# A change to a kernel

A Trainium2 kernel in Tile. Each change is traced through the code before it is run; then its result is given, and at the end why.

## The inputs

From the reference program:

~~~python
D_MODEL = 1024
BATCH = 1
SEQ = 512
DEPTH = 2
GROUP_W = D_MODEL // 2
HEAD_DIM = 64
N_HEADS = GROUP_W // HEAD_DIM
D_MIX = 3 * GROUP_W
NORM_EPS = 1e-6
DECAY_LORA = 64
ICL_LORA = 64
RWKV_IN = 3 * GROUP_W + DECAY_LORA + ICL_LORA
GN_EPS = 64e-5
CONV_W = 4
LRU_C = 8.0
Q_LORA = D_MODEL // 4
KV_LORA = D_MODEL // 8
QK_NOPE = 64
QK_ROPE = 32
V_DIM = HEAD_DIM
ROPE_BASE = 10000.0
Q_BLOCK = 128
SPLITS = (RWKV_IN, GROUP_W, GROUP_W, GROUP_W, Q_LORA, KV_LORA, QK_ROPE, GROUP_W)
D_IN = RWKV_IN + GROUP_W + GROUP_W + GROUP_W + Q_LORA + KV_LORA + QK_ROPE + GROUP_W
kernel_name = "hybrid_rwkv7_rglru_mla_heads"
~~~

The reference program's inputs, by name, type and shape:

~~~text
x: float32 [1, 512, 1024]
ln_g: float32 [2, 1024]
w_in: float32 [2, 1024, 4128]
rwkv_mu: float32 [2, 1664]
rwkv_w0: float32 [2, 512]
rwkv_w2: float32 [2, 64, 512]
rwkv_a0: float32 [2, 512]
rwkv_a2: float32 [2, 64, 512]
rwkv_k_k: float32 [2, 512]
rwkv_k_a: float32 [2, 512]
rwkv_r_k: float32 [2, 8, 64]
rwkv_lnx_g: float32 [2, 512]
rwkv_lnx_b: float32 [2, 512]
lru_conv_w: float32 [2, 4, 512]
lru_conv_b: float32 [2, 512]
lru_ga_w: float32 [2, 8, 64, 64]
lru_ga_b: float32 [2, 512]
lru_gx_w: float32 [2, 8, 64, 64]
lru_gx_b: float32 [2, 512]
lru_lam: float32 [2, 512]
lru_out_g: float32 [2, 512]
mla_q_norm_g: float32 [2, 256]
mla_w_uq: float32 [2, 256, 768]
mla_kv_norm_g: float32 [2, 128]
mla_w_ukv: float32 [2, 128, 1024]
mla_out_g: float32 [2, 512]
w_out: float32 [2, 1536, 1024]
final_g: float32 [1024]
~~~

## The kernel

This version passes the check below. Parts that the changes do not touch are left out, as marked.

~~~python
from contextlib import ExitStack
import concourse.bass as bass
import concourse.tile as tile
from concourse import mybir
from concourse._compat import with_exitstack
F32 = mybir.dt.float32
F32R = mybir.dt.float32r
BF16 = mybir.dt.bfloat16
I32 = mybir.dt.int32
AF = mybir.ActivationFunctionType
ALU = mybir.AluOpType
AX = mybir.AxisListType
PSUM = bass.MemoryType.PSUM
T = 512
D = 1024
DEPTH = 2
NH = 8
EPS = 1e-6
GN_EPS = 64e-5
LAT = 416
NEG = -1e30
EH = 0.6065306597126334
_VEC = [
# ... lines 24 to 26 left out
VO = {}
# ... lines 28 to 31 left out
NV = _o
_CST = [("ident", 128), ("amask", 128), ("cen", 128)]
CO = {}
# ... lines 35 to 38 left out
NCST = _o
@with_exitstack
def body(ctx, tc, x, wc, wl, wo, w2a2, gagx, wuq, wukv, vec, ln_g, fin_g, cst, out, depth=DEPTH):
    nc = tc.nc
    V, A, G = nc.vector, nc.scalar, nc.gpsimd
    P1 = ctx.enter_context(tc.tile_pool(name="p1", bufs=1))
    SB = ctx.enter_context(tc.tile_pool(name="sb", bufs=1))
    PS = ctx.enter_context(tc.tile_pool(name="ps", bufs=1, space=PSUM))
    DR = ctx.enter_context(tc.tile_pool(name="dr", bufs=1, space=bass.MemoryType.DRAM))
    cnt = [0]
    QS, QH = "sssssussussu", "sssus,ssssu,uuu,u sssus,ssssu,uuu,u sssus,ssssu,uuu,u u,uuu,uu,uuuuuuuu"
    BN = (2, 2, 0, 0)
    ORD1 = "M0 L0 L1 C0 M1 C1 P0 L2 O0 M2 U1 O1 C2 U2 P1 L3 M3 C3 U0 P2 O2"
    ORD2 = "G0 U3 G1 P3 G2 Z0 Z1 O3 G3 X0 f4 Z2 f0 f1 J0 f2 J1 K0 f3 V0 K1 V1 f5 V2 V3"
    ORD3 = "B0 H0 H1 H2 H3 A3 H4 H5 H6 H7 N0 A2 B1 g0 g1 R0 t0 t6 t1 t2 t4 Y0 t5 t3 t7 T0 g2 g3 T1"
    LO = "0ig12uw3yvcm"
    Q1 = "aoooottttaaaooookvvqvkqvkqkqqqqq"
    WA, WB, WC, WD = 4, 2, 2, 5
    def tl(tag, shape, dt=F32, bufs=1):
        cnt[0] += 1
        return SB.tile(list(shape), dt, tag=tag, name=f"{tag}_{cnt[0]}", bufs=bufs)
    def g2(shape=(128, 512)):
        return tl("g2", shape, F32, bufs=11)
    def c2(shape=(128, 512), dt=F32):
        return tl("c2", shape, dt, bufs=7)
    def c4(shape, dt=F32):
        return tl("c4", shape, dt, bufs=10)
    def c8(shape):
        return tl("c8", shape, F32, bufs=1)
    def am(shape):
        return tl("am", shape, F32, bufs=2)
    def sm(shape):
        return tl("sm", shape, F32, bufs=24)
    def ps(shape=(128, 512)):
        cnt[0] += 1
        return PS.tile(list(shape), F32, tag="ps", name=f"ps_{cnt[0]}", bufs=2)
    def ck(shape=(128, 512)):
        cnt[0] += 1
        return PS.tile(list(shape), F32, tag="ck", name=f"ck_{cnt[0]}", bufs=2)
    def acc(shape=(128, 512)):
        cnt[0] += 1
        return PS.tile(list(shape), F32, tag="acc", name=f"acc_{cnt[0]}", bufs=4)
    def spill():
        cnt[0] += 1
        return DR.tile([128, 512], F32, name=f"dr_{cnt[0]}")
    last = [None]
    cur = [None]
    SETS = {"S": "sigmoid_and_others", "E": "natural_log_exp_and_others", "Q": "sqrt_and_others"}
    NOSYNC = mybir.DependencyInfo(mybir.DependencyClass.NoSync, mybir.DependencyReason.DATA)
    def chained(ins):
        ins = getattr(ins, "ins", ins)
        if last[0] is not None:
            tc.add_manual_dep(ins, last[0].name, NOSYNC, reason="table order")
        last[0] = ins
    PE = nc.tensor
    def act(out, in_, func, **kw):
        st = {AF.Sigmoid: "S", AF.Tanh: "S", AF.Sqrt: "Q"}.get(func, "E")
        if cur[0] != st:
            chained(A.preload_act_table_set(SETS[st]))
            cur[0] = st
        chained(A.activation(out=out, in_=in_, func=func, **kw))
    def copy(out, in_, **kw):
        i = A.activation(out=out, in_=in_, func=AF.Copy, **kw)
        return getattr(i, "ins", i)
    C = P1.tile([128, NCST], F32, name="C")
    xv = x.rearrange("(n p) d -> p n d", p=128)
    hsrc = {(tt, n): xv[:, tt, n * 512:(n + 1) * 512] for tt in range(4) for n in range(2)}
    h, hss, hg, xn = {}, {}, {}, {}
    def norm_gains(g):
        gb = c4([128, D])
        nc.sync.dma_start(out=gb, in_=g.partition_broadcast(128))
        return gb
    def x_load(tt):
        h[tt] = c4([128, D])
        for n in range(2):
            nc.sync.dma_start(out=h[tt][:, n * 512:(n + 1) * 512], in_=hsrc[tt, n])
    vecs = P1.tile([128, DEPTH, NV], F32, name="vecs")
    cmk = g2([128, 2, 128])
    raws, gb0 = {}, c4([128, D])
    def raw_weights(j, hf):
        raws[j, hf] = tl("wr", [128, 512], F32, bufs=3)
        nc.sync.dma_start(out=raws[j, hf], in_=wc[0, j, :, 4 * hf:4 * hf + 4, :].rearrange("p k c -> p (k c)"))
    loads = {
        "i": lambda: nc.sync.dma_start(out=C[:, 0:128], in_=cst[:, 0:128]),
        "v": lambda: nc.sync.dma_start(out=vecs, in_=vec),
        "c": lambda: nc.sync.dma_start(out=C[:, 128:NCST], in_=cst[:, 128:NCST]),
        "g": lambda: nc.sync.dma_start(out=gb0, in_=ln_g[0].partition_broadcast(128)),
        "m": lambda: nc.sync.dma_start(out=cmk, in_=cst[:, NCST + 1280:NCST + 1536].rearrange("p (a b) -> p a b", a=2)),
        "u": lambda: raw_weights(12, 0),
        "w": lambda: raw_weights(12, 1),
# ... lines 129 to 132 left out
    def cc(n):
        return C[:, CO[n][0]:CO[n][1]]
    ident, amask, cen = cc("ident"), cc("amask"), cc("cen")
    bones = P1.tile([128, 128], F32R, name="bones")
    cmask = P1.tile([128, 128], F32, name="cmask")
    ones2 = P1.tile([128, 2], F32, name="ones2")
    G.memset(ones2, 1.0)
    smask = P1.tile([128, 8, 64], F32, name="smask")
    G.memset(smask, 1.0)
    G.memset(smask[:, :, 0:1], 0.0)
    omu = P1.tile([128, DEPTH, 13], F32, name="omu")
    def rsqrt(ms, shape, tag=None):
        y, t = [tl(tag, shape, bufs=2) if tag else sm(shape) for _ in range(2)]
        V.tensor_scalar(out=y.bitcast(I32), in0=ms.bitcast(I32), scalar1=1, scalar2=None, op0=ALU.logical_shift_right)
        V.tensor_scalar(out=y.bitcast(I32), in0=y.bitcast(I32), scalar1=-1.0, scalar2=float(0x5F3759DF), op0=ALU.mult, op1=ALU.add)
        for _ in range(3):
            V.tensor_tensor(out=t, in0=y, in1=y, op=ALU.mult)
            V.scalar_tensor_tensor(out=t, in0=t, scalar=-0.5, in1=ms, op0=ALU.mult, op1=ALU.mult)
            V.scalar_tensor_tensor(out=y, in0=t, scalar=1.5, in1=y, op0=ALU.add, op1=ALU.mult)
        return y
    def f(ap):
        return ap.bitcast(F32)
    def split(src, H, L, eng_l=None):
        copy(H, src)
        return (eng_l or V).tensor_tensor(out=L, in0=src, in1=f(H), op=ALU.subtract)
    behind, hc = [], {}
    wn = [0]
    wmod = [4]
    def weights(src, n=512, raw=None):
        if raw is None:
            raw = tl("wr", [128, n], F32, bufs=3)
            nc.sync.dma_start(out=raw, in_=src)
        H = tl("wH", [128, n], F32R, bufs=4)
        L = tl("wL", [128, n], F32R, bufs=4)
        wn[0] += 1
        i = copy(H, raw)
        if behind:
            tc.add_manual_dep(i, behind.pop(0).name, NOSYNC, reason="issue order")
        (V if wn[0] % wmod[0] == 0 else G).tensor_tensor(out=L, in0=raw, in1=f(H), op=ALU.subtract)
        return H, L
    def mm3(o, a, b, start, stop):
        PE.matmul(o, a[0], b[0], start=start, stop=False)
        PE.matmul(o, a[0], b[1], start=False, stop=False)
        PE.matmul(o, a[1], b[0], start=False, stop=stop)
    def h_half(tt, n):
        if n == 0:
            hss[tt] = sm([128, 2])
        junk = g2()
        A.activation(out=junk, in_=h[tt][:, n * 512:(n + 1) * 512], func=AF.Square, scale=1.0 / 32.0, accum_out=hss[tt][:, n:n + 1])
    def h_rstd(tt):
        ms = sm([128, 1])
        V.scalar_tensor_tensor(out=ms, in0=hss[tt][:, 0:1], scalar=EPS, in1=hss[tt][:, 1:2], op0=ALU.add, op1=ALU.add)
        return rsqrt_ln(ms, [128, 1])
    def rsqrt_ln(ms, shape):
        y, t = sm(shape), sm(shape)
        act(y, ms, AF.Ln)
        act(y, y, AF.Exp, scale=-0.5)
        V.tensor_tensor(out=t, in0=y, in1=y, op=ALU.mult)
        V.scalar_tensor_tensor(out=t, in0=t, scalar=-0.5, in1=ms, op0=ALU.mult, op1=ALU.mult)
        V.scalar_tensor_tensor(out=y, in0=t, scalar=1.5, in1=y, op0=ALU.add, op1=ALU.mult)
        return y
    sp8 = P1.tile([128, DEPTH, 4], F32, name="sp8")
    nsp8 = P1.tile([128, DEPTH, 4], F32, name="nsp8")
# ... lines 196 to 198 left out
        V.scalar_tensor_tensor(out=l0, in0=lam, scalar=-1.0, in1=lam, op0=ALU.mult, op1=ALU.min)
        act(l1, l0, AF.Exp)
        V.tensor_scalar(out=l2, in0=l1, scalar1=2.0, scalar2=None, op0=ALU.add)
        V.reciprocal(out=l3, in_=l2)
        V.tensor_tensor(out=l1, in0=l1, in1=l3, op=ALU.mult)
        V.tensor_tensor(out=l2, in0=l1, in1=l1, op=ALU.mult)
        V.tensor_scalar(out=l3, in0=l2, scalar1=1.0 / 17.0, scalar2=1.0 / 15.0, op0=ALU.mult, op1=ALU.add)
# ... lines 206 to 208 left out
        V.tensor_tensor(out=l3, in0=l3, in1=l1, op=ALU.mult)
        V.tensor_scalar(out=l0, in0=lam, scalar1=-1.0, scalar2=0.0, op0=ALU.mult, op1=ALU.max)
        V.scalar_tensor_tensor(out=l0, in0=l3, scalar=2.0, in1=l0, op0=ALU.mult, op1=ALU.add)
        V.tensor_scalar(out=sp8, in0=l0, scalar1=8.0, scalar2=None, op0=ALU.mult)
        V.tensor_scalar(out=nsp8, in0=l0, scalar1=-8.0, scalar2=None, op0=ALU.mult)
    def norm_start(l, gb):
        xn[l] = (tl("xH", [128, 8, T], F32R), tl("xL", [128, 8, T], F32R), gb)
    def norm_gain(l, tt, n):
        hg[tt, n] = g2()
        (G, V)[n].tensor_tensor(out=hg[tt, n], in0=h[tt][:, n * 512:(n + 1) * 512], in1=xn[l][2][:, n * 512:(n + 1) * 512], op=ALU.mult)
# ... lines 219 to 238 left out
    def final_tile(tt):
        rs = h_rstd(tt)
        for n in range(2):
            y = hg[tt, n]
            if n:
                V.tensor_scalar(out=y, in0=y, scalar1=rs, scalar2=None, op0=ALU.mult)
            else:
                copy(y, y, scale=rs)
            (nc.sync, nc.scalar)[n].dma_start(out=ov[:, tt, n * 512:(n + 1) * 512], in_=y)
    def one_layer(l):
        def vc(n, j):
            o = VO[n] + j
            return vecs[:, l, o:o + 1]
        xH, xL, _ = xn[l]
        def xk(k):
            return xH[:, k, :], xL[:, k, :]
        def proj(j, halves=False):
            if halves:
                o = acc()
                W = [weights(wc[l, j, :, 4 * hf:4 * hf + 4, :].rearrange("p k c -> p (k c)"), raw=raws.pop((j, hf), None)) for hf in range(2)]
# ... lines 259 to 269 left out
        def proj_parts(j):
            o = acc()
            def part(hf):
                H, L = weights(wc[l, j, :, 4 * hf:4 * hf + 4, :].rearrange("p k c -> p (k c)"))
                for k in range(4):
                    s = slice(k * 128, (k + 1) * 128)
                    kk = 4 * hf + k
                    mm3(o, (H[:, s], L[:, s]), xk(kk), kk == 0, kk == 7)
            return o, [lambda: part(0), lambda: part(1)]
        def gate_raw(j, o=None):
            o = o or proj(j)
            z = g2()
            copy(z, o)
            return z
        def silu(z):
            s = g2()
            act(s, z, AF.Sigmoid)
            G.tensor_tensor(out=z, in0=z, in1=s, op=ALU.mult)
            return z
        def gate(j, o=None):
            return silu(gate_raw(j, o))
        def token_sums(sq):
            o = ck([128, 8])
            for tt in range(4):
                PE.matmul(o[:, 2 * tt:2 * tt + 2], sq[:, tt * 128:(tt + 1) * 128], ones2, start=True, stop=True)
            return o
        def mix_rstd(s, root=rsqrt):
            ms = sm([128, 8])
            V.tensor_scalar(out=ms, in0=s, scalar1=1.0 / 512.0, scalar2=EPS, op0=ALU.mult, op1=ALU.add)
            return root(ms, [128, 8])
        def ysplit(y, eng=None):
            t = c4([128, 2, T], F32R)
            split(y, t[:, 0, :], t[:, 1, :], eng or V)
            return t
        def out_steps(m, y):
            W, os = {}, {}
            def step(n, tt, k):
                if tt == 0 and k == 0:
                    W[n] = [weights(wo[l, m, n, :, i, :]) for i in range(4)]
                if k == 0:
                    os[n, tt] = tl("hp", [128, 512], bufs=3), acc()
                    nc.sync.dma_start(out=os[n, tt][0], in_=hsrc[tt, n])
                hp, o = os[n, tt]
                c = slice(tt * 128, (tt + 1) * 128)
                mm3(o, (y[k][:, 0, c], y[k][:, 1, c]), W[n][k], k == 0, k == 3)
                if k == 3:
                    V.tensor_tensor(out=hp, in0=o, in1=hp, op=ALU.add)
                    hd = spill()
                    nc.sync.dma_start(out=hd, in_=hp)
                    hsrc[tt, n] = hd
            return [lambda n=n, tt=tt, k=k: step(n, tt, k) for n in range(2) for tt in range(4) for k in range(4)]
        def out_parts(m, y, rs):
            os = {}
            def part(n, k):
                if k == 0:
                    for tt in range(4):
                        os[tt] = tl("hp", [128, 512], bufs=3), acc()
                        nc.sync.dma_start(out=os[tt][0], in_=hsrc[tt, n])
                W = weights(wo[l, m, n, :, k, :])
                for tt in range(4):
                    c = slice(tt * 128, (tt + 1) * 128)
                    mm3(os[tt][1], (y[k][:, 0, c], y[k][:, 1, c]), W, k == 0, k == 3)
                for tt in range(4) if k == 3 else ():
                    hp, o = os[tt]
                    V.scalar_tensor_tensor(out=hp, in0=o, scalar=rs[:, 2 * tt:2 * tt + 1], in1=hp, op0=ALU.mult, op1=ALU.add)
                    hd = spill()
                    nc.sync.dma_start(out=hd, in_=hp)
                    hsrc[tt, n] = hd
            return [lambda n=n, k=k: part(n, k) for n in range(2) for k in range(4)]
        def out_proj(m, y, rs, final):
# ... lines 340 to 344 left out
            for n in range(2):
                hps, os = {}, {}
                def start(tt):
                    hps[tt] = tl("hp", [128, 512], bufs=3)
                    nc.sync.dma_start(out=hps[tt], in_=hsrc[tt, n])
                    os[tt] = acc()
                def mm(tt, k, W):
                    c = slice(tt * 128, (tt + 1) * 128)
                    mm3(os[tt], (y[k][:, 0, c], y[k][:, 1, c]), W, k == 0, k == 3)
                def finish(tt):
                    o, hp = os[tt], hps[tt]
                    if final and n == 0:
                        h[tt] = c4([128, D])
                    hv = h[tt][:, n * 512:(n + 1) * 512] if final else hp
                    if rs is None:
# ... lines 360 to 362 left out
                    if not final or l + 1 < depth:
                        hd = spill()
                        nc.sync.dma_start(out=hd, in_=hv)
                        hsrc[tt, n] = hd
                    if final:
# ... lines 368 to 371 left out
                if final and n == 1:
                    W = [weights(wo[l, m, n, :, k, :]) for k in range(4)]
# ... lines 374 to 378 left out
                else:
                    for tt in range(4):
                        start(tt)
                    for k in range(4):
                        W = weights(wo[l, m, n, :, k, :])
                        for tt in range(4):
                            mm(tt, k, W)
                        if k == 1 and callable(rs):
                            rs = rs()
                    for tt in range(4):
                        finish(tt)
        wmod[0] = WD
        def mixed(j, halves=False):
            o = proj(j, halves)
            pd = tl("hp", [128, T + 1], bufs=3)
            G.memset(pd[:, 0:1], 0.0)
            copy(pd[:, 1:T + 1], o, scale=vc("mu", j))
            m = g2()
            V.scalar_tensor_tensor(out=m, in0=o, scalar=omu[:, l, j:j + 1], in1=pd[:, 0:T], op0=ALU.mult, op1=ALU.add)
            return m
        w2, wa, wlo = c4([128, 2, T], F32R), c4([128, 2, T], F32R), c4([128, T], F32R)
        lo, hi = slice(0, 64), slice(64, 128)
        for i, rr in enumerate((lo, hi)):
            wf = g2()
            nc.sync.dma_start(out=wf, in_=w2a2[l, i])
            copy(w2[:, i, :], wf)
            G.tensor_tensor(out=wlo[rr], in0=wf[rr], in1=f(w2[rr, i, :]), op=ALU.subtract)
        m = mixed(12, True)
        act(m[lo], m[lo], AF.Tanh)
        for i, (rr, ro) in enumerate(((lo, hi), (hi, lo))):
            split(m[rr], wa[rr, i, :], wa[ro, i, :])
        AM = [am([128, 32, 128]) for _ in range(2)]
        UV = tl("UV", [128, 4, 8, 128])
        PC = tl("PC", [128, 4, 8], bufs=2)
        BT, AR, bonus = [], [], []
        def head_sums(s):
            H, L = c2(dt=F32R), c2(dt=F32R)
            split(s, H, L)
            o = ps()
            PE.matmul(o, bones, H, start=True, stop=False)
            PE.matmul(o, bones, L, start=False, stop=True)
            return o
        def ch8(ap):
            return ap.rearrange("p (c s) -> p c s", c=8)
        def ch42(ap, par):
            return ap.rearrange("p (c e s) -> p c e s", c=4, e=2)[:, :, par, :]
        sig, mix = {}, {}
        def low_rank(p):
            c = slice(p * 128, (p + 1) * 128)
            for i, (n, rr) in enumerate((("w0", lo), ("a0", hi))):
                o = ps()
                PE.matmul(o, w2[:, i, c], wa[:, i, :], start=True, stop=False)
                PE.matmul(o, wlo[rr, c], wa[rr, i, :], start=False, stop=True)
                s = g2()
                act(s, o, AF.Sigmoid, bias=vc(n, p))
                sig[n, p] = s
        def mixes(p):
            mix[p] = mixed(p, p == 0), mixed(4 + p), mixed(8 + p)
        def chain(p):
            r, k, v = mix[p]
            cl, a = sig["w0", p], sig["a0", p]
            V.tensor_tensor_scan(out=cl, data0=smask.rearrange("p c s -> p (c s)"), data1=cl, initial=0.0, op0=ALU.mult, op1=ALU.add)
            pw = g2([128, 8, 65])
            G.memset(pw[:, :, 0:1], 1.0)
            act(pw[:, :, 1:65], ch8(cl), AF.Exp, scale=-EH)
            Q = cl
            act(Q, cl, AF.Exp, scale=EH)
            sq = c2()
            A.activation(out=sq, in_=k, func=AF.Square, scale=vc("k_k", p))
            o = head_sums(sq)
            V.tensor_scalar(out=sq, in0=o, scalar1=1e-24, scalar2=None, op0=ALU.max)
            y, t = g2(), c2()
            act(y, sq, AF.Ln, scale=65536.0)
            act(y, y, AF.Exp, scale=-0.5)
# ... lines 453 to 456 left out
            V.scalar_tensor_tensor(out=kk, in0=k, scalar=vc("k_k", p), in1=y, op0=ALU.mult, op1=ALU.mult)
            ar = c4([128, 2, T])
            V.scalar_tensor_tensor(out=ch8(ar[:, 0, :]), in0=ch8(kk), scalar=-256.0, in1=pw[:, :, 0:64], op0=ALU.mult, op1=ALU.mult)
            b = kk
            V.scalar_tensor_tensor(out=b, in0=kk, scalar=256.0, in1=a, op0=ALU.mult, op1=ALU.mult)
            V.tensor_scalar(out=a, in0=a, scalar1=1.0, scalar2=vc("k_a", p), op0=ALU.subtract, op1=ALU.mult)
            V.scalar_tensor_tensor(out=k, in0=a, scalar=1.0, in1=k, op0=ALU.add, op1=ALU.mult)
            G.tensor_tensor(out=ch8(ar[:, 1, :]), in0=ch8(r), in1=pw[:, :, 1:65], op=ALU.mult)
            copy(PC[:, p, :], pw[:, :, 64])
            bk = c4([128, 8, 2, 64])
            for par in range(2):
                G.tensor_tensor(out=bk[:, par::2, par, :], in0=ch42(b, par), in1=ch42(Q, par), op=ALU.mult)
                G.tensor_tensor(out=bk[:, par::2, 1 - par, :], in0=ch42(k, par), in1=ch42(Q, par), op=ALU.mult)
            AR.append(ar)
            mix[p] += (bk,)
        def bonus_term(p):
            r, k, v, _ = mix[p]
            bo = r
            V.scalar_tensor_tensor(out=bo, in0=r, scalar=vc("r_k", p), in1=k, op0=ALU.mult, op1=ALU.mult)
            o = head_sums(bo)
            V.tensor_tensor(out=bo, in0=o, in1=v, op=ALU.mult)
            A.activation(out=bo, in_=bo, func=AF.Identity, bias=vc("lnx_b", p))
            bd = spill()
            nc.sync.dma_start(out=bd, in_=bo)
            bonus.append(bd)
        def products(p):
            ar, bk = AR[p], mix[p][3]
            for par in range(2):
                for e in range(2):
                    rr = slice(e * 64, (e + 1) * 64)
                    o = ps([128, 4, 128])
                    for cp in range(4):
                        ch = 2 * cp + par
                        PE.matmul(o[:, cp, :].rearrange("p (x s) -> p x s", x=2), bk[rr, ch, :, :].rearrange("p x s -> p (x s)"),
                                  ar[rr, :, ch * 64:(ch + 1) * 64], start=True, stop=True)
                    V.tensor_tensor(out=AM[par][:, p * 8 + e * 4:p * 8 + e * 4 + 4, :], in0=o,
                                    in1=amask.unsqueeze(1).to_broadcast([128, 4, 128]), op=ALU.mult)
            bt = c4([128, 8, 128])
            for j in range(2):
                o = ps()
                for i in range(4):
                    PE.transpose(o[:, i * 128:(i + 1) * 128], bk[:, 4 * j + i, :, :].rearrange("p x s -> p (x s)"), ident)
                copy(bt[:, 4 * j:4 * j + 4, :].rearrange("p a b -> p (a b)"), o)
            BT.append(bt)
        def values(p):
            v = mix[p][2]
            o = ps([128, 4, 128])
            for cp in range(4):
                PE.matmul(o[64:128, cp, :], v[:, (2 * cp) * 64:(2 * cp + 1) * 64], cen, start=True, stop=True)
                PE.matmul(o[0:64, cp, :], v[:, (2 * cp + 1) * 64:(2 * cp + 2) * 64], cen, start=True, stop=True)
            copy(UV[64:128, p, 0::2, :], o[64:128])
            copy(UV[0:64, p, 1::2, :], o[0:64])
        gza = []
        steps = {"L": low_rank, "M": mixes, "C": chain, "O": bonus_term, "P": products, "U": values}
        def run(order):
            for s in order.split():
                steps[s[0]](int(s[1]))
        run(ORD1)
        if l == 0:
            decay_rates()
        wmod[0] = WA
        gza = []
        def gate_a(p):
            z = gate(13 + p)
            zd = spill()
            nc.sync.dma_start(out=zd, in_=z)
            gza.append(zd)
        steps["G"] = gate_a
        gz = []
        steps["Z"] = lambda j: gz.append(gate(21 + j))
        yb = []
        stb = {}
        gw = tl("w2", [128, 2, 4, 64])
        nc.sync.dma_start(out=gw, in_=gagx[l])
        st = {}
        def lru_a(*js, o=None):
            for j in js:
                o = o or proj(17 + j)
                ub = g2([128, T + 3])
                G.memset(ub[:, 0:3], 0.0)
                copy(ub[:, 3:], o)
                xc = g2()
                A.activation(out=xc, in_=o, func=AF.Identity, scale=vc("cw", 12 + j), bias=vc("cb", j))
                for t in range(3):
                    V.scalar_tensor_tensor(out=xc, in0=ub[:, t:t + T], scalar=vc("cw", 4 * t + j), in1=xc, op0=ALU.mult, op1=ALU.add)
                gt = []
                for w in range(2):
                    o = ps()
                    for e in range(2):
                        hr = slice(64 * e, 64 * e + 64)
                        PE.matmul(o[hr, :], gw[hr, w, j, :], xc[hr, :], start=True, stop=True)
                    s = g2()
                    act(s, o, AF.Sigmoid, bias=vc("gx_b" if w else "ga_b", j))
                    gt.append(s)
                G.tensor_tensor(out=gt[1], in0=gt[1], in1=xc, op=ALU.mult)
                th = g2()
                act(th, gt[0], AF.Tanh, scale=sp8[:, l, j:j + 1])
                st[j] = (gt[0], gt[1], th)
                o = None
        def lru_b(*js):
            for j in js:
                a, bx, th = st[j]
                act(a, a, AF.Exp, scale=nsp8[:, l, j:j + 1])
                a2 = g2()
                G.tensor_tensor(out=a2, in0=a, in1=a, op=ALU.mult)
                V.scalar_tensor_tensor(out=a2, in0=a2, scalar=1.0, in1=th, op0=ALU.add, op1=ALU.mult)
                V.tensor_scalar(out=a2, in0=a2, scalar1=1.0e-34, scalar2=None, op0=ALU.max)
                st[j] += (a2,)
            for j in js:
# ... lines 566 to 571 left out
                if j == 0:
                    stb[0] = tl("sqn", [128, T])
                    A.activation(out=stb[0], in_=hs, func=AF.Square)
                else:
# ... lines 576 to 580 left out
        def substitute():
            X = c4([128, 32, 32])
            for q in range(4):
                par, blk = q // 2, q % 2
                rows = slice(32 * q, 32 * q + 32)
                V.transpose(out=X[rows].rearrange("p t s -> p (t s)"), in_=AM[par][rows, :, blk * 32:(blk + 1) * 32].rearrange("p s t -> p t s"))
            tm = tl("xt", [128, 240])
            for k in range(1, 31):
                n = 31 - k
# ... lines 590 to 593 left out
            V.memset(X.rearrange("p t s -> p (t s)")[:, 0:1024:33], 1.0)
            X1 = inv["X1"] = c4([128, 32, 32])
            V.transpose(out=X1.rearrange("p s y -> p (s y)"), in_=X.rearrange("p t s -> p s t"))
            TT = inv["T"] = c8([128, 32, 64])
            for q in range(4):
                par, blk = q // 2, q % 2
                rows = slice(32 * q, 32 * q + 32)
                if blk == 1:
                    G.memset(TT[rows, :, 0:32], 0.0)
                V.transpose(out=TT[rows, :, blk * 32:(blk + 1) * 32].rearrange("p s t -> p t s"), in_=X[rows].rearrange("p t s -> p (t s)"))
        def corner_left(hf):
            go = ck([128, 16, 32])
            for i in range(16):
                for par in range(2):
                    r0 = slice(64 * par, 64 * par + 32)
                    r1 = slice(64 * par + 32, 64 * par + 64)
                    sy = 16 * hf + i
                    PE.matmul(go[r1, i, :], AM[par][r0, sy, 32:64], inv["X1"][r0, :, sy], start=True, stop=True)
            gs = inv[hf] = c2([128, 16, 32])
            for par in range(2):
                r1 = slice(64 * par + 32, 64 * par + 64)
                copy(gs[r1], go[r1])
        def corner_right(hf):
            xo, TT = ck([128, 16, 32]), inv["T"]
            for i in range(16):
                for par in range(2):
                    r0 = slice(64 * par, 64 * par + 32)
                    r1 = slice(64 * par + 32, 64 * par + 64)
                    PE.matmul(xo[r0, i, :], inv[hf][r1, i, :], TT[r1, 16 * hf + i, 32:64], start=True, stop=True)
            for par in range(2):
                r0 = slice(64 * par, 64 * par + 32)
                copy(TT[r0, 16 * hf:16 * hf + 16, 32:64], xo[r0])
        R0 = []
        def a_values(p):
            wmod[0] = WB
            if p == 0:
                R0.extend(c4([128, 4, 4, 64]) for _ in range(2))
            o = ck([128, 8, 64])
            for e in range(2):
                for cp in range(4):
                    for par in range(2):
                        kr_ = slice(64 * (1 - par), 64 * (1 - par) + 64)
                        ur = slice(64 * par, 64 * par + 64)
                        PE.matmul(o[ur, e * 4 + cp, :], AM[par][kr_, p * 8 + e * 4 + cp, 0:64], UV[kr_, p, 2 * cp + par, e * 64:(e + 1) * 64],
                                  start=True, stop=True)
            for e in range(2):
                copy(R0[e][:, p, :, :], o[:, 4 * e:4 * e + 4, :])
        PX = {}
        def fill(n):
            if n % 2 == 0:
                PX[n // 2] = proj_parts((24, 17, 18)[n // 2])
            PX[n // 2][1][n % 2]()
            if n == 1:
                gz.append(gate(24, PX[0][0]))
            elif n % 2:
                lru_a(n // 2 - 1, o=PX[n // 2][0])
        steps.update({"X": lambda _: substitute(), "J": corner_left, "K": corner_right, "V": a_values, "f": fill})
        yts = []
        vr = tl("vr", [128, 4, 4, 2])
        S = [None] * 8
        def chunk(ch):
            cp, par = ch // 2, ch % 2
            ur = slice(64 * par, 64 * par + 64)
            rt = None
            if ch:
                rt = c2([128, 2, 4, 64])
                uo = [ck([128, 4, 64]) for _ in range(2)]
                for p in range(4):
                    for e in range(2):
                        hr = slice(64 * e, 64 * e + 64)
                        PE.matmul(uo[e][ur, p, :], AR[p][hr, 0, ch * 64:(ch + 1) * 64], S[ch][hr, p, :], start=True, stop=True)
                for e in range(2):
# ... lines 666 to 708 left out
        def group_norm():
            V.tensor_scalar(out=vr, in0=vr, scalar1=1.0 / 64.0, scalar2=GN_EPS, op0=ALU.mult, op1=ALU.add)
            rs = rsqrt(vr, [128, 4, 4, 2], "vr2")
            for cp in range(4):
                V.tensor_tensor(out=yts[cp], in0=yts[cp], in1=rs[:, cp].unsqueeze(3).to_broadcast([128, 4, 2, 64]), op=ALU.mult)
        lat, ln_t, gzc = {}, {}, []
        misc = {}
        def lat_products(kk):
            wmod[0] = WC
            if kk == 0:
                lat.update((tt, acc([128, LAT])) for tt in range(4))
                ktab = misc["k"] = tl("xt", [128, 2, 4, 32])
                nc.sync.dma_start(out=ktab, in_=cst[:, NCST + 1024:NCST + 1280].rearrange("p (e n c) -> p e n c", e=2, n=4))
            W = weights(wl[l, :, kk, :], LAT)
            for tt in range(4):
                c = slice(tt * 128, (tt + 1) * 128)
                mm3(lat[tt], (xH[:, kk, c], xL[:, kk, c]), W, kk == 0, kk == 7)
# ... lines 726 to 751 left out
        def b_sums(_):
            misc["rsb"] = mix_rstd(token_sums(stb[0]))
        def b_split(_):
            yb[:] = [ysplit(y) for y in yb]
# ... lines 756 to 759 left out
        rsb = misc["rsb"]
        qtab = c4([128, 2, T])
        nc.sync.dma_start(out=qtab, in_=cst[:, NCST:NCST + 1024].rearrange("p (e t) -> p e t", e=2))
        latT = {}
        def lat_step(s):
            p = ps()
            if s == 3:
                for tt in range(4):
                    PE.transpose(p[0:64, tt * 128:(tt + 1) * 128], ln_t[tt][:, 384:448], ident)
                latT[3] = p
                return
            for tt in range(4):
                PE.transpose(p[:, tt * 128:(tt + 1) * 128], ln_t[tt][:, s * 128:(s + 1) * 128], ident)
            H, L = (lambda t: (t[:, 0, :], t[:, 1, :]))(c4([128, 2, T], F32R))
            gv = vc("qn_g", s) if s < 2 else vc("kvn_g", 0)
            copy(H, p, scale=gv)
            V.scalar_tensor_tensor(out=L, in0=p, scalar=gv, in1=f(H), op0=ALU.mult, op1=ALU.subtract)
            latT[s] = H, L
        ya = []
        def ya_step(p):
            bo, zz = g2(), g2()
            nc.sync.dma_start(out=bo, in_=bonus[p])
            nc.sync.dma_start(out=zz, in_=gza[p])
            G.tensor_tensor(out=bo, in0=bo, in1=zz, op=ALU.mult)
            o = ps()
            for cp in range(4):
                PE.transpose(o[:, cp * 128:(cp + 1) * 128], yts[cp][:, p, :, :].rearrange("p a b -> p (a b)"), ident)
            V.scalar_tensor_tensor(out=zz, in0=o, scalar=vc("lnx_g", p), in1=zz, op0=ALU.mult, op1=ALU.mult)
            V.tensor_tensor(out=zz, in0=zz, in1=bo, op=ALU.add)
            ya.append(ysplit(zz))
        op1 = out_parts(1, yb, rsb)
        WW = {}
        seqs = {"t": [lambda s=s: lat_step(s) for s in range(4)], "a": [lambda p=p: ya_step(p) for p in range(4)], "o": op1}
        K2 = am([128, 4, 2, T])
        def key_step(p):
# ... lines 795 to 798 left out
            s = slice(p * 128, (p + 1) * 128)
            mm3(o, (WK[0][:, s], WK[1][:, s]), latT[2], True, True)
            copy(K2[0:64, p, 0, :], o[0:64, :])
            copy(K2[64:128, p, 1, :], o[64:128, :])
            if p == 0:
                copy(K2[64:128, 0, 0, :], kr[0:64, :])
                copy(K2[0:64, 0, 1, :], kr[0:64, :])
            else:
                V.tensor_copy(out=K2[64:128, p, 0, :], in_=K2[64:128, 0, 0, :])
                V.tensor_copy(out=K2[0:64, p, 1, :], in_=K2[0:64, 0, 1, :])
        uvt = tl("UV", [128, 2, 2048])
        Vt = uvt[:, 0, :].rearrange("p (t h i) -> p t h i", t=4, h=8)
        PT = uvt[:, 1, :].rearrange("p (k t) -> p k t", k=4)
        def value_step(tt):
            if tt == 0:
                WW["v"] = weights(wukv[l, :, 512:1024])
            WV = WW["v"]
            c = slice(tt * 128, (tt + 1) * 128)
            o = ps()
            mm3(o, (latT[2][0][:, c], latT[2][1][:, c]), WV, True, True)
            copy(Vt[:, tt, :, :].rearrange("p h i -> p (h i)"), o)
        qT = am([128, 8, T])
        def query_step(h):
            hh, i = h // 4, h % 4
            if i == 0:
                WW["q"] = [weights(wuq[l, hh, :, k, :]) for k in range(2)]
            WQ = WW["q"]
            o = acc()
            s = slice(i * 128, (i + 1) * 128)
            for k in range(2):
                mm3(o, (WQ[k][0][:, s], WQ[k][1][:, s]), latT[k], k == 0, k == 1)
            V.tensor_tensor(out=qT[:, h, :], in0=o, in1=qtab[:, i % 2, :], op=ALU.mult)
# ... lines 831 to 834 left out
        yc = []
        stc = tl("sqn", [128, T])
        Pm = {}
        def score_steps(p):
# ... lines 839 to 843 left out
            P = {}
# ... lines 845 to 849 left out
            def step(e, qt):
                n, i = (qt + 1) * 128, 4 * e + qt
                hd = 2 * p + e
                o = acc()
                PE.matmul(o[:, 0:n], qT[:, hd, qt * 128:n], K2[:, p, e, 0:n], start=True, stop=True)
                V.tensor_tensor(out=o[:, qt * 128:n], in0=o[:, qt * 128:n], in1=cmask, op=ALU.add)
                V.tensor_reduce(out=nm[:, i:i + 1], in_=o[:, 0:n], axis=AX.X, op=ALU.max, negate=True)
                pm = P[e, qt]
                act(pm[:, 0:n], o[:, 0:n], AF.Exp, bias=nm[:, i:i + 1], accum_out=su[:, i:i + 1])
                rc = sm([128, 1])
                V.reciprocal(out=rc, in_=su[:, i:i + 1])
                V.tensor_scalar(out=pm[:, 0:n], in0=pm[:, 0:n], scalar1=rc, scalar2=None, op0=ALU.mult)
            return [lambda e=e, qt=qt: step(e, qt) for qt in range(4) for e in range(2)]
        def heads(p, fill):
            ot = ck()
            for kt in range(4):
                n = (4 - kt) * 128
                pts = []
                for e in range(2):
                    o = ps()
                    for qt in range(kt, 4):
                        PE.transpose(o[:, (qt - kt) * 128:(qt - kt + 1) * 128], Pm[p][e, qt][:, kt * 128:(kt + 1) * 128], ident)
                    pt = PT[:, 2 * (kt % 2) + e, :]
                    copy(pt[:, 0:n], o[:, 0:n])
                    pts.append(pt)
                fill[kt]()
                for e in range(2):
                    PE.matmul(ot[e * 64:(e + 1) * 64, kt * 128:T], Vt[:, kt, 2 * p + e, :], pts[e][:, 0:n], start=(kt == 0), stop=(kt == 3))
            if p == 0:
                A.activation(out=stc, in_=ot, func=AF.Square)
            else:
                sq = g2()
                A.activation(out=sq, in_=ot, func=AF.Square)
                G.tensor_tensor(out=stc, in0=stc, in1=sq, op=ALU.add)
            y = g2()
            V.scalar_tensor_tensor(out=y, in0=ot, scalar=vc("mla_g", p), in1=gzc[p], op0=ALU.mult, op1=ALU.mult)
            yc.append(y)
        units = out_steps(0, ya)
        ahead = []
        def emit(s):
            for t in s:
                q = ahead if t == "s" else units
                if q:
                    q.pop(0)()
        ahead += score_steps(0)
        emit(QS)
        for p, s in enumerate(QH.split(" ")):
            emit("s" * len(ahead))
            if p < 3:
                ahead += score_steps(p + 1)
            heads(p, [lambda t=t: emit(t) for t in s.split(",")])
        emit("u" * 32)
        out_proj(2, [ysplit(y) for y in yc], lambda: mix_rstd(token_sums(stc), rsqrt_ln), True)
    norm_start(0, gb0)
    for tt in range(4):
# ... lines 905 to 908 left out
        if tt == 3:
            with tc.issue_after(getattr(last_v, "ins", last_v)):
                V.tensor_scalar(out=omu, in0=vecs[:, :, 0:13], scalar1=-1.0, scalar2=1.0, op0=ALU.mult, op1=ALU.add)
                V.tensor_copy(out=bones, in_=cmk[:, 1, :])
# ... lines 913 to 915 left out
def _constants():
    import numpy as np
    f32 = np.float32
    p = np.arange(128)
    ident = np.eye(128, dtype=f32)
    bones = (p[:, None] // 64 == p[None, :] // 64).astype(f32)
    s = p[:, None] % 64
    t = p[None, :] % 64
    amask = np.where(p[None, :] < 64, s < t, s <= t).astype(f32)
    cmask = np.where(p[None, :] <= p[:, None], 0.0, NEG).astype(f32)
    inv = (f32(10000.0) ** (-np.arange(16, dtype=f32) * f32(2.0) / f32(32.0))).astype(f32)
    ang = np.arange(T, dtype=f32)[:, None] * inv[None, :]
    cos, sin = np.cos(ang).astype(f32), np.sin(ang).astype(f32)
    c2, s2 = np.concatenate([cos, cos], 1), np.concatenate([-sin, sin], 1)
    sc = f32(96.0 ** -0.5)
    qt = np.empty((128, 2, T), f32)
    qt[0:64, 0] = sc
    qt[64:96, 0] = c2.T * sc
    qt[96:128, 0] = s2.T * sc
    qt[64:128, 1] = sc
    qt[0:32, 1] = c2.T * sc
    qt[32:64, 1] = s2.T * sc
    kc = c2.reshape(4, 128, 32).transpose(1, 0, 2).reshape(128, 128)
    ks = s2.reshape(4, 128, 32).transpose(1, 0, 2).reshape(128, 128)
    parts = {"ident": ident, "amask": amask, "cen": ident - bones / f32(64.0)}
    return np.ascontiguousarray(np.concatenate([parts[n] for n, _ in _CST] + [qt.reshape(128, 1024), kc, ks, cmask, bones], axis=1))
def _layout(i):
    import numpy as np
    i = {k: np.asarray(v) for k, v in i.items()}
    w = i["w_in"]
    L = DEPTH
    cols = np.concatenate([np.arange(0, 1664), np.arange(1664, 3200), np.arange(3616, 4128)])
    wc = w[:, :, cols].reshape(L, 8, 128, 29, 128).transpose(0, 3, 2, 1, 4)
    lc = np.arange(3200, 3616)
    wl = w[:, :, lc].reshape(L, 8, 128, LAT).transpose(0, 2, 1, 3)
    wo = i["w_out"].reshape(L, 3, 4, 128, 2, 512).transpose(0, 1, 4, 3, 2, 5)
    w2a2 = np.stack([np.concatenate([i[n], i[n]], axis=1) for n in ("rwkv_w2", "rwkv_a2")], axis=1)
    gg = np.stack([i["lru_ga_w"], i["lru_gx_w"]], axis=1).reshape(L, 2, 4, 128, 64).transpose(0, 3, 1, 2, 4)
    uq = i["mla_w_uq"].reshape(L, 2, 128, 8, 96)
    hc = []
    for h in range(8):
        n, r = np.arange(64), np.arange(64, 96)
        sw = np.concatenate([r[16:], r[:16]])
        o = np.concatenate([n, r, sw]) if h % 2 == 0 else np.concatenate([r, sw, n])
        hc.append(uq[:, :, :, h, :][..., o])
    uq = np.stack(hc, axis=3).reshape(L, 2, 128, 2, 4, 128).transpose(0, 3, 2, 1, 4, 5).reshape(L, 2, 128, 2, 512)
    ukv = i["mla_w_ukv"].reshape(L, 128, 8, 128)
    ukv = np.concatenate([ukv[..., :64].reshape(L, 128, 512), ukv[..., 64:].reshape(L, 128, 512)], axis=2)
    def ch(a, n):
        return a.reshape(L, n, 128).transpose(2, 0, 1)
    vs = {
        "mu": ch(i["rwkv_mu"], 13), "w0": ch(i["rwkv_w0"], 4), "a0": ch(i["rwkv_a0"], 4), "k_k": ch(i["rwkv_k_k"], 4),
        "k_a": ch(i["rwkv_k_a"], 4), "r_k": ch(i["rwkv_r_k"].reshape(L, 512), 4), "lnx_g": ch(i["rwkv_lnx_g"], 4),
        "lnx_b": ch(i["rwkv_lnx_b"], 4), "cw": ch(i["lru_conv_w"].reshape(L, 2048), 16), "cb": ch(i["lru_conv_b"], 4),
        "ga_b": ch(i["lru_ga_b"], 4), "gx_b": ch(i["lru_gx_b"], 4), "lam": ch(i["lru_lam"], 4), "out_g": ch(i["lru_out_g"], 4),
        "mla_g": ch(i["mla_out_g"], 4), "qn_g": ch(i["mla_q_norm_g"], 2), "kvn_g": ch(i["mla_kv_norm_g"], 1), "ln_g": ch(i["ln_g"], 8),
    }
    vec = np.concatenate([vs[n] for n, _ in _VEC], axis=2)
    arrays = {
        "x": i["x"][0], "wc": wc, "wl": wl, "wo": wo, "w2a2": w2a2, "gagx": gg, "wuq": uq, "wukv": ukv, "vec": vec,
        "ln_g": i["ln_g"], "fin_g": i["final_g"], "cst": _constants(),
    }
    return {k: np.ascontiguousarray(v) for k, v in arrays.items()}
_ORDER = ["x", "wc", "wl", "wo", "w2a2", "gagx", "wuq", "wukv", "vec", "ln_g", "fin_g", "cst"]
def kernel(**inputs):
    import numpy as _np
    import concourse.bacc as _bacc
    import concourse.tile as _tile
    from concourse import mybir as _mybir
    from concourse.bass_utils import run_bass_kernel_spmd as _run
    nc = _bacc.Bacc("TRN2", target_bir_lowering=False, num_devices=1)
    lay = _layout(inputs)
    arrays, args = {}, []
    for name in _ORDER:
        a = lay[name]
        arrays[f"in_{name}_dram"] = a
        args.append(nc.dram_tensor(f"in_{name}_dram", a.shape, _mybir.dt.from_np(a.dtype), kind="ExternalInput").ap())
    args.append(nc.dram_tensor("out_0_dram", (T, D), F32, kind="ExternalOutput").ap())
    with _tile.TileContext(nc) as tc:
        body(tc, *args)
    r = _run(nc, [arrays], core_ids=[0])
    return r.results[0]["out_0_dram"].reshape(1, T, D)
~~~

## The check

Each version is built for the chip and then run in the instruction-level simulator with its race detector on. The run must end, and the outputs must be finite and agree with the reference within bounds. A version can fail by a data race, a semaphore race, a deadlock, NaN or inf, wrong values, a read of memory that it has not written, or a refusal by the build. The simulator fills memory that was never written with NaN and refuses most reads of bytes that still belong to an earlier tile. Tile gives a tile its slot at its first write; tiles of one tag take their slots in the order in which the code first writes them, while other ready work may be reordered; a deadlock over slots is found when the kernel is built. The race detector takes semaphore waits and drains, with what follows from them, as order. Queue order serves between TensorE's matmuls and transposes, except in the row-tile case below; on another engine it does not order a compute instruction's write after an earlier compute instruction's read, whatever the distance. It also counts as data races, when nothing orders them, two engines on one PSUM bank and 32-partition quadrant, reads included; two matmuls from different row tiles of one tiling mode into one bank and quadrant; and two Pool instructions in which different Q7 cores both read or both write the same 16 partitions, the cores being counted from each operand's start partition. A wait on an engine's compute instruction covers its earlier compute instructions. Most reads of SBUF or PSUM bytes last written under another tensor's name are refused, padding included.

## Change 1, to the kernel above

~~~diff
--- before.py
+++ after.py
@@ -58,7 +58,7 @@
         cnt[0] += 1
         return SB.tile(list(shape), dt, tag=tag, name=f"{tag}_{cnt[0]}", bufs=bufs)
     def g2(shape=(128, 512)):
-        return tl("g2", shape, F32, bufs=11)
+        return tl("g2", shape, F32, bufs=12)
     def c2(shape=(128, 512), dt=F32):
         return tl("c2", shape, dt, bufs=7)
     def c4(shape, dt=F32):
@@ -85,6 +85,7 @@
     cur = [None]
     SETS = {"S": "sigmoid_and_others", "E": "natural_log_exp_and_others", "Q": "sqrt_and_others"}
     NOSYNC = mybir.DependencyInfo(mybir.DependencyClass.NoSync, mybir.DependencyReason.DATA)
+    SYNC = mybir.DependencyInfo(mybir.DependencyClass.Sync, mybir.DependencyReason.DATA)
     def chained(ins):
         ins = getattr(ins, "ins", ins)
         if last[0] is not None:
@@ -396,13 +397,13 @@
             m = g2()
             V.scalar_tensor_tensor(out=m, in0=o, scalar=omu[:, l, j:j + 1], in1=pd[:, 0:T], op0=ALU.mult, op1=ALU.add)
             return m
-        w2, wa, wlo = c4([128, 2, T], F32R), c4([128, 2, T], F32R), c4([128, T], F32R)
+        w2, wa, wlo = c4([128, 2, T], F32R), c4([128, 2, T], F32R), c4([128, 2, T], F32R)
         lo, hi = slice(0, 64), slice(64, 128)
         for i, rr in enumerate((lo, hi)):
             wf = g2()
             nc.sync.dma_start(out=wf, in_=w2a2[l, i])
             copy(w2[:, i, :], wf)
-            G.tensor_tensor(out=wlo[rr], in0=wf[rr], in1=f(w2[rr, i, :]), op=ALU.subtract)
+            G.tensor_tensor(out=wlo[:, i, :], in0=wf, in1=f(w2[:, i, :]), op=ALU.subtract)
         m = mixed(12, True)
         act(m[lo], m[lo], AF.Tanh)
         for i, (rr, ro) in enumerate(((lo, hi), (hi, lo))):
@@ -428,7 +429,7 @@
             for i, (n, rr) in enumerate((("w0", lo), ("a0", hi))):
                 o = ps()
                 PE.matmul(o, w2[:, i, c], wa[:, i, :], start=True, stop=False)
-                PE.matmul(o, wlo[rr, c], wa[rr, i, :], start=False, stop=True)
+                PE.matmul(o, wlo[:, i, c], wa[:, i, :], start=False, stop=True)
                 s = g2()
                 act(s, o, AF.Sigmoid, bias=vc(n, p))
                 sig[n, p] = s
@@ -482,14 +483,15 @@
         def products(p):
             ar, bk = AR[p], mix[p][3]
             for par in range(2):
+                os = ps([128, 4, 128]), ck([128, 4, 128])
+                for cp in range(4):
+                    for e in range(2):
+                        rr = slice(e * 64, (e + 1) * 64)
+                        ch = 2 * cp + par
+                        PE.matmul(os[e][:, cp, :].rearrange("p (x s) -> p x s", x=2), bk[rr, ch, :, :].rearrange("p x s -> p (x s)"),
+                                  ar[rr, :, ch * 64:(ch + 1) * 64], start=True, stop=True)
                 for e in range(2):
-                    rr = slice(e * 64, (e + 1) * 64)
-                    o = ps([128, 4, 128])
-                    for cp in range(4):
-                        ch = 2 * cp + par
-                        PE.matmul(o[:, cp, :].rearrange("p (x s) -> p x s", x=2), bk[rr, ch, :, :].rearrange("p x s -> p (x s)"),
-                                  ar[rr, :, ch * 64:(ch + 1) * 64], start=True, stop=True)
-                    V.tensor_tensor(out=AM[par][:, p * 8 + e * 4:p * 8 + e * 4 + 4, :], in0=o,
+                    V.tensor_tensor(out=AM[par][:, p * 8 + e * 4:p * 8 + e * 4 + 4, :], in0=os[e],
                                     in1=amask.unsqueeze(1).to_broadcast([128, 4, 128]), op=ALU.mult)
             bt = c4([128, 8, 128])
             for j in range(2):
@@ -526,8 +528,9 @@
         steps["Z"] = lambda j: gz.append(gate(21 + j))
         yb = []
         stb = {}
-        gw = tl("w2", [128, 2, 4, 64])
-        nc.sync.dma_start(out=gw, in_=gagx[l])
+        gw = [g2([128, 4, 128]) for _ in range(2)]
+        for w in range(2):
+            nc.sync.dma_start(out=gw[w], in_=gagx[l, :, w])
         st = {}
         def lru_a(*js, o=None):
             for j in js:
@@ -542,9 +545,7 @@
                 gt = []
                 for w in range(2):
                     o = ps()
-                    for e in range(2):
-                        hr = slice(64 * e, 64 * e + 64)
-                        PE.matmul(o[hr, :], gw[hr, w, j, :], xc[hr, :], start=True, stop=True)
+                    PE.matmul(o, gw[w][:, j, :], xc, start=True, stop=True)
                     s = g2()
                     act(s, o, AF.Sigmoid, bias=vc("gx_b" if w else "ga_b", j))
                     gt.append(s)
@@ -870,11 +871,13 @@
                     for qt in range(kt, 4):
                         PE.transpose(o[:, (qt - kt) * 128:(qt - kt + 1) * 128], Pm[p][e, qt][:, kt * 128:(kt + 1) * 128], ident)
                     pt = PT[:, 2 * (kt % 2) + e, :]
-                    copy(pt[:, 0:n], o[:, 0:n])
+                    made = copy(pt[:, 0:n], o[:, 0:n])
                     pts.append(pt)
                 fill[kt]()
                 for e in range(2):
-                    PE.matmul(ot[e * 64:(e + 1) * 64, kt * 128:T], Vt[:, kt, 2 * p + e, :], pts[e][:, 0:n], start=(kt == 0), stop=(kt == 3))
+                    i = PE.matmul(ot[e * 64:(e + 1) * 64, kt * 128:T], Vt[:, kt, 2 * p + e, :], pts[e][:, 0:n], start=(kt == 0), stop=(kt == 3))
+                    if e == 0:
+                        tc.add_manual_dep(getattr(i, "ins", i), made.name, SYNC, reason="both heads")
             if p == 0:
                 A.activation(out=stc, in_=ot, func=AF.Square)
             else:
@@ -950,7 +953,10 @@
     wl = w[:, :, lc].reshape(L, 8, 128, LAT).transpose(0, 2, 1, 3)
     wo = i["w_out"].reshape(L, 3, 4, 128, 2, 512).transpose(0, 1, 4, 3, 2, 5)
     w2a2 = np.stack([np.concatenate([i[n], i[n]], axis=1) for n in ("rwkv_w2", "rwkv_a2")], axis=1)
-    gg = np.stack([i["lru_ga_w"], i["lru_gx_w"]], axis=1).reshape(L, 2, 4, 128, 64).transpose(0, 3, 1, 2, 4)
+    gs = np.stack([i["lru_ga_w"], i["lru_gx_w"]], axis=1).reshape(L, 2, 4, 2, 64, 64)
+    gg = np.zeros((L, 128, 2, 4, 128), gs.dtype)
+    for e in range(2):
+        gg[:, 64 * e:64 * e + 64, :, :, 64 * e:64 * e + 64] = gs[:, :, :, e].transpose(0, 3, 1, 2, 4)
     uq = i["mla_w_uq"].reshape(L, 2, 128, 8, 96)
     hc = []
     for h in range(8):
~~~

### Trace

1. The hunks, in order.
 - `g2` goes from 11 to 12 slots. Its largest shape is `[128, 8, 65]`, so 2080 B a slot.
 - `SYNC`: a new dependency constant, used only in `heads`.
 - `wlo` becomes `[128, 2, T]` (tag `c4`), and both planes are written over all 128 rows.
 - `low_rank`: the second matmul goes from K=64 to K=128.
 - `products`: tag `ps` plus tag `ck`, `e` now inner to `cp`, with both evacuations after the matmuls.
 - `gw`: the own tag `w2` `[128, 2, 4, 64]` becomes two `g2` tiles `[128, 4, 128]`.
 - `lru_a`: one K=128 matmul for each gate in place of two K=64 ones.
 - `heads`: a manual dependency from the `e == 0` matmul to the second copy.
 - `_layout`: `gg` becomes block diagonal, `(L, 128, 2, 4, 128)`.

2. Space. The `g2` slot adds 2080 B. `w2` as a tag is printed only at `gw`, and its 2048 B go. `wlo` at 4096 B equals the `c4` slot size already set by `w2`/`wa` and by `gb`. Net growth is 32 B a partition. The total cannot be formed, since tags sit in omitted lines.

3. `wlo` values. `w2a2` concatenates `[i[n], i[n]]`, so rows 0..63 and 64..127 of `wf` hold the same matrix. `wf` is written whole by its DMA, and `w2[:, i, :]` whole by `copy`. The new subtract therefore writes all 128 rows of both planes. `split(m[rr], wa[rr, i, :], wa[ro, i, :])` puts H in `rr` and L in `ro`, so both halves of `wa[:, i, :]` are written. The second matmul gives Wl·H + Wl·L, where it used to give Wl·H. That adds a tiny correct term, so the values stay right.

4. `products` banks. Do two row tiles meet in one bank? For e=0 the rows are 0..63 and the target is the `ps` tile; for e=1 the rows are 64..127 and the target is the `ck` tile. Each tile is 512 fp32, one 2 KiB bank. PSUM holds 2 + 2 + 4 = 8 banks, as before. The two row tiles write different banks, which satisfies what the Trainium skill's PSUM page says of row tiles. In `ORD1` no `ck` tile is printed as held across a `P` step, and each `os[e]` is released by its `V.tensor_tensor`. The two `ck` slots suffice here.

5. `gg` and the gate matmul. `gs[:, :, :, e]` has shape (L, 2, 4, 64, 64); transpose (0, 3, 1, 2, 4) gives (L, 64, 2, 4, 64), matching the slice assigned. Off-diagonal blocks are zero from `np.zeros`. `gagx[l, :, w]` is [128, 4, 128], the tile's shape. `PE.matmul(o, gw[w][:, j, :], xc)` yields the former two half outputs, with K=128, M=128, N=512 in one bank. Sound.

6. `heads` dependency. `copy` returns the instruction, and `made` after the loop is that of e=1. It precedes both matmuls in code order, so the edge points backward and makes no cycle. Whether `DependencyClass.Sync` is accepted is the builder's affair; the printed code only shows `NoSync`.

7. Slots of `g2`. How long do the two `gw` tiles live? Their first writes are the DMAs placed after `run(ORD1)` and before the steps `G`..`V` are run. Their last readers are the `lru_a` calls for the last `j`. `fill(3)` calls `lru_a(0, ...)` and `fill(5)` calls `lru_a(1, ...)`, both in `ORD2`. Channels 2 and 3 must come from other steps; `ORD3` has `A3` and `A2`, which fit `lru_a(3)` and `lru_a(2)`, after `B0`. The binding lines for `A` and `B` are left out.

8. Start of `ORD2`. `mix[3]` holds r, k, v (3), `gw` 2, a gate's z and s 2: seven of 12. With `Z0` and `Z1` kept in `gz`, nine. `O3` then spills the bonus and frees `mix[3]`. No trouble here.

9. Middle of `ORD2`. `gz` collects `Z0`, `Z1`, `Z2` and `gate(24)` at `f1`: four tiles held until the left-out tail of `lru_b` uses them. `f3` leaves `st[0] = (gt[0], gt[1], th)`, three tiles. At `f5` the holders are gz 4 + gw 2 + st[0] 3 = 9. `ub`, `xc`, and the first `s` make 12; the second `s` takes `ub`'s slot after the three convolution steps; `th` takes `xc`'s slot after the Pool multiply. This just fits.

10. Start of `ORD3`. Held: gz 4, st[0] 3, st[1] 3, gw 2, in all 12 of 12. `B0` fits `lru_b(0, 1)`, whose first loop does `a2 = g2()` and writes it with `G.tensor_tensor(out=a2, in0=a, in1=a, ...)`. Can any of the 12 be released first?
 - `th` is read by the next instruction, `V.scalar_tensor_tensor(out=a2, in0=a2, ..., in1=th)`, which needs `a2`.
 - `a` and `bx` feed later steps of the same call, as do two of the `gz` tiles; the other two wait for `B1`.
 - `gw` waits for `A3`/`A2`, whose own `ub` is a later first write of tag `g2`, so it cannot pass `a2`.
 The thirteenth tile waits for ever.

11. Check of that count against the earlier constant. Without `gw` in the tag the holders are 10, and `a2` is the eleventh; the second `a2` waits for a slot that later steps for j=0 give up. So 11 was exactly enough. The change brings two long-lived tiles and only one extra slot.

12. Could `B0` and `A` mean something else? `b_sums(_)` and `b_split(_)` ignore their argument and fit the single steps `R0` and `Y0`. `B0`/`B1` fit two `lru_b` calls, with `A3 A2` between them. If `B0` took a single channel, its first `a2` would still be the thirteenth tile.

13. Weighing. The arithmetic hunks and the PSUM banks hold up. The slot count in `g2` at the first `lru_b` exceeds 12 by one, on every schedule, because first writes of a tag keep code order. The doubt left is in the unprinted step bindings. The forecast is a cycle over slots, found when the kernel is built.

Verdict before the run: it deadlocks (chance of passing: 17 in 100).

### Result

The version deadlocked.

~~~text
DeadlockException: Deadlock detected!
Tile hp_603_3109 (needed by I-3111, InstDMACopy from kernel.py::328) is waiting for a slot of tag 'hp' of pool 'sb' (bufs=3); all of that tag's slots are held by hp_597_3100, hp_599_3103, hp_601_3106.
Tile g2_402_2061 (needed by I-2062, InstTensorTensor from kernel.py::562) is waiting for a slot of tag 'g2' of pool 'sb' (bufs=12); all of that tag's slots are held by g2_267_1241, g2_268_1242, g2_315_1464, g2_324_1506, g2_355_1699, g2_364_1741, g2_381_1900, g2_383_1904, g2_384_1907, g2_396_2012, g2_398_2016, g2_399_2019.
Tile wH_536_2841 (needed by I-2843, InstActivation from kernel.py::102) is waiting for a slot of tag 'wH' of pool 'sb' (bufs=4); all of that tag's slots are held by wH_524_2769, wH_527_2787, wH_530_2805, wH_533_2823.
Tile acc_518_2761 (needed by I-2773, InstMatmult from kernel.py::175) is waiting for a slot of tag 'acc' of pool 'ps' (bufs=4); all of that tag's slots are held by acc_434_2287, acc_480_2576, acc_496_2656, acc_505_2699.
Tile wr_548_2905 (needed by I-2906, InstDMACopy from kernel.py::165) is waiting for a slot of tag 'wr' of pool 'sb' (bufs=3); all of that tag's slots are held by wr_535_2839, wr_542_2869, wr_545_2887.
If the tiles on a line above must be live at the same time, raise bufs= for their tag or give some of them another tag.
  line 1000, in kernel: with _tile.TileContext(nc) as tc:
~~~

## Trying a fix

Steps 10 and 11 found it: g2_402_2061, first written at line 562, is the `a2` of `lru_b`, and the 12 listed g2 holders include both long-lived `gw` tiles. They need slots outside `g2`; `hp` has three 2080 B slots, without printed use until `A2`.

~~~diff
--- before.py
+++ after.py
@@ -59,5 +59,5 @@
         return SB.tile(list(shape), dt, tag=tag, name=f"{tag}_{cnt[0]}", bufs=bufs)
     def g2(shape=(128, 512)):
-        return tl("g2", shape, F32, bufs=12)
+        return tl("g2", shape, F32, bufs=11)
     def c2(shape=(128, 512), dt=F32):
         return tl("c2", shape, dt, bufs=7)
@@ -529,5 +529,5 @@
         yb = []
         stb = {}
-        gw = [g2([128, 4, 128]) for _ in range(2)]
+        gw = [tl("hp", [128, 4, 128], bufs=3) for _ in range(2)]
         for w in range(2):
             nc.sync.dma_start(out=gw[w], in_=gagx[l, :, w])
~~~

Without `gw`, `g2` has the holders of the passing kernel, for which 11 slots sufficed. The `pd` tiles of `mixed` release `hp` before the weights arrive, and `gw` is likely finished at `A2`, ahead of the printed output projections. One `hp` slot remains meanwhile. Space falls by 2080 B against the failing version. The risks are an unprinted `hp` user and a fault hidden so far, such as the `SYNC` edge in `heads`. Chance of passing: 82 in 100.

The patched version passed the check.

The run confirms that `gw` fits in `hp` and that 11 `g2` slots suffice; it was not run on a chip. The patch cures the fault: it shortens the list of tiles held at `a2` and keeps every arithmetic hunk. It gives up the added `g2` slot and leaves one `hp` slot while `gw` lives. That `hp` has no hidden user and that `gw` is finished at `A2` were guesses at left-out lines. The `SYNC` edge was not tested alone.

## Why change 1 failed

The rule is Tile's: tiles of one tag get their slots in the order in which the code first writes them, and a slot is free only after its tile's last use. A tile whose last reader depends on a waiting first write of the same tag, or on a later first write of that tag, cannot release its slot while that write waits. When this holds for every tile in the tag's slots, the write waits for ever. Before the change the gate weights had the tag `w2` to themselves, so no `g2` slot waited for their last reader.

On a chip. The build stops while the instructions are being ordered, so no program exists and nothing reaches a chip.

The trace in hindsight. The forecast was right. Step 10 decided it, and the message's twelve holders match its count of 4 + 3 + 3 + 2. Step 11's arithmetic, ten holders and `a2` as the eleventh, agrees with the patched version, which passes with 11 slots.

Steps 7, 10 and 12 rested on unprinted bindings of `A` and `B` and on the hidden part of `lru_b`. The message settles that all twelve slots are held when the Pool multiply that writes `a2` asks for one.

Step 6's doubt over `DependencyClass.Sync` is settled for the check: the patched version keeps the edge, builds and passes. The hunks of steps 3, 4 and 5 also stand in the patched version, which agrees with their finding that the values and the banks hold.

To carry over. When a change moves long-lived tiles into a shared tag, count every tile held at the tightest first write and compare with `bufs`, including tiles whose last reader depends on that write or on a later first write of the tag. Where the tag has no slot to spare at that write, one added slot does not pay for two added tiles that are both held there.
